# A change to a kernel

A Trainium2 kernel in Tile. Each change is traced through the code before it is run; then its result is given, and at the end why.

## The inputs

From the reference program:

~~~python
D_MODEL = 1024
BATCH = 1
SEQ = 512
DEPTH = 2
HG_HEADS = 4
HG_DK = 128
HG_DV = 128
HG_CHUNK = 64
HG_QK = HG_HEADS * HG_DK
HG_W = HG_HEADS * HG_DV
SG_GROUPS = 4
SG_CHUNK = 128
SG_W = 512
SG_GW = SG_W // SG_GROUPS
AT_QHEADS = 8
AT_KVHEADS = 2
AT_HD = 64
AT_WINDOW = 128
AT_BLOCK = 128
AT_W = AT_QHEADS * AT_HD
AT_KVW = AT_KVHEADS * AT_HD
ROPE_THETA = 10000.0
N_BRANCH = 3
EPS = 1e-6
N_IN = 3 * HG_QK + 2 * HG_W + 3 * SG_W + 2 * AT_W + 2 * AT_KVW + N_BRANCH * D_MODEL
kernel_name = 'hybrid_hgrn2_gmlp_swa_gated_block'
_drawn_inputs = setup_inputs
def setup_inputs(seed: int = 0) -> dict:
    key = jax.random.key(seed)
    ks = jax.random.split(key, 16)
    f32 = jnp.float32
    nrm = lambda k, shape, scale: jax.random.normal(k, shape, f32) * scale
    return {
        'x': jax.random.normal(ks[0], (BATCH, SEQ, D_MODEL), f32),
        'w_in': nrm(ks[1], (DEPTH, D_MODEL, N_IN), D_MODEL ** -0.5),
        'norm_gain': 1.0 + nrm(ks[2], (DEPTH, D_MODEL), 0.02),
        'lb_logits': nrm(ks[3], (DEPTH, 2 * HG_QK), 1.0),
        'hg_norm_gain': 1.0 + nrm(ks[4], (DEPTH, HG_HEADS, HG_DV), 0.02),
        'sg_ln_gain': 1.0 + nrm(ks[5], (DEPTH, SG_W), 0.02),
        'sg_ln_bias': nrm(ks[6], (DEPTH, SG_W), 0.02),
        'w_spatial': nrm(ks[7], (DEPTH, SG_GROUPS, SG_CHUNK, SG_CHUNK), SG_CHUNK ** -0.5),
        'b_spatial': 1.0 + nrm(ks[8], (DEPTH, SG_GROUPS, SG_CHUNK), 0.02),
        'q_norm_gain': 1.0 + nrm(ks[9], (DEPTH, AT_HD), 0.02),
        'k_norm_gain': 1.0 + nrm(ks[10], (DEPTH, AT_HD), 0.02),
        'sink_logits': nrm(ks[11], (DEPTH, AT_QHEADS), 0.5),
        'w_branch_a': nrm(ks[12], (DEPTH, HG_W, D_MODEL), HG_W ** -0.5),
        'w_branch_b': nrm(ks[13], (DEPTH, SG_W, D_MODEL), SG_W ** -0.5),
        'w_branch_c': nrm(ks[14], (DEPTH, AT_W, D_MODEL), AT_W ** -0.5),
        'w_out': nrm(ks[15], (DEPTH, D_MODEL, D_MODEL), D_MODEL ** -0.5),
    }
def setup_inputs(seed=0):
    import zlib
    import numpy as np
    out = dict(_drawn_inputs(seed))
    spreads = {}
    factors = {'hg_norm_gain': 6.476,
     'sg_ln_gain': 8.0,
     'sg_ln_bias': 8.0,
     'b_spatial': 8.0,
     'q_norm_gain': 8.0,
     'k_norm_gain': 8.0,
     'sink_logits': 8.0}
    for name, (base, spread) in spreads.items():
        noise = np.random.default_rng([zlib.crc32(name.encode()), seed]).standard_normal(out[name].shape)
        drawn = base * np.exp(spread * noise) if base else spread * noise
        out[name] = __import__('jax').numpy.asarray(drawn.astype(out[name].dtype))
    for name, factor in factors.items():
        out[name] = (out[name] * factor).astype(out[name].dtype)
    return out
~~~

## The kernel

This version passes the check below.

~~~python
import numpy as np
import concourse.bass as bass
from concourse import mybir
from concourse.masks import make_identity
F32 = mybir.dt.float32
F32R = mybir.dt.float32r
I32 = mybir.dt.int32
AF = mybir.ActivationFunctionType
ALU = mybir.AluOpType
AX = mybir.AxisListType.X
PSUM = bass.MemoryType.PSUM
P = 128
D = 1024
T = 512
L = 2
NT = T // P
KT = D // P
H = 4
EPS = 1e-6
NEG = -3.0e38
GC1 = 0.044715
GC2 = 2.0 * 0.7978845608028654
C_QA, C_FF, C_FB, C_IA, C_ZA = 0, 512, 1024, 1536, 2048
C_UB, C_VB, C_ZB = 2560, 3072, 3584
C_QC, C_KV, C_ZC = 4096, 4608, 4864
C_GA, C_GB, C_GC = 5376, 6400, 7424
R_LNG, R_LNB, R_BS, R_GQ, R_GQS, R_GK, R_GKS, R_SINK, R_LEN = 0, 512, 1024, 1536, 1600, 1664, 1728, 1792, 1800
V_LB, V_HG, V_LEN = 0, 16, 24
def weight_plan():
    plan = []
    def nat(c):
        plan.append(("n", c, 0))
        plan.append(("n", c, 1))
    for c in (C_QC, C_QC + 256):
        nat(c)
    for g in range(2):
        plan.append(("z", g))
    nat(C_KV)
    for g in range(2, 4):
        plan.append(("z", g))
    for c in (C_IA, C_IA + 256):
        nat(c)
    for h in range(H):
        for c in (C_QA, C_FF, C_FB, C_ZA):
            plan.append(("t", c + P * h))
    for br, cg in ((2, C_GC), (0, C_GA), (1, C_GB)):
        if br == 0:
            nat(C_VB)
            nat(C_VB + 256)
            for g in range(4):
                plan.append(("t", C_UB + P * g))
                plan.append(("t", C_ZB + P * g))
        for j in range(KT):
            plan.append(("t", cg + P * j))
            if j % 2 == 0:
                plan.append(("b", br, j))
    for u in range(4):
        plan.append(("o", u, 0))
        plan.append(("o", u, 1))
    return plan
PLAN = weight_plan()
NW = len(PLAN)
def pack_weights(w_in, wa, wb, wc, wo):
    out = np.empty((L * NW, P, 1024), w_in.dtype)
    for l in range(L):
        wi = w_in[l].reshape(KT, P, -1)
        wcp = wc[l].reshape(2, 4, 64, D).transpose(1, 0, 2, 3)
        br = [w.reshape(4, P, D) for w in (wa[l], wb[l], wcp)]
        w2 = wo[l].reshape(KT, P, D)
        for i, it in enumerate(PLAN):
            if it[0] == "t":
                blk = wi[:, :, it[1] : it[1] + P]
            elif it[0] == "z":
                g = C_ZC + it[1] * 64
                blk = np.concatenate([wi[:, :, g : g + 64], wi[:, :, g + 256 : g + 320]], axis=2)
            elif it[0] == "n":
                blk = wi[4 * it[2] : 4 * it[2] + 4, :, it[1] : it[1] + 256]
            elif it[0] == "b":
                w = br[it[1]]
                j = it[2]
                blk = np.concatenate([w[:, :, j * P : (j + 1) * P], w[:, :, (j + 1) * P : (j + 2) * P]], axis=0)
            else:
                blk = w2[4 * it[2] : 4 * it[2] + 4, :, it[1] * 256 : it[1] * 256 + 256]
            out[l * NW + i] = blk.transpose(1, 0, 2).reshape(P, 1024)
    return out
def custom(tile, off, dims):
    a = tile[:]
    return bass.AP(a.tensor, a.offset + off, [list(a.ap[0])] + [list(d) for d in dims])
def hybrid_kernel(tc, x, wpk, brow, gainb, pvec, wsp, trig, amask, imask, out):
    nc = tc.nc
    from contextlib import ExitStack
    with ExitStack() as es:
        cp = es.enter_context(tc.tile_pool(name="const", bufs=1))
        wp = es.enter_context(tc.tile_pool(name="wts", bufs=4))
        sb = es.enter_context(tc.tile_pool(name="work", bufs=2))
        pp = es.enter_context(tc.tile_pool(name="psum", bufs=3, space=PSUM))
        dp = es.enter_context(tc.tile_pool(name="spill", bufs=1, space=bass.MemoryType.DRAM))
        build(nc, tc, cp, wp, sb, pp, dp, x, wpk, brow, gainb, pvec, wsp, trig, amask, imask, out)
N_RAW, N_HI, N_LO = 4, 4, 4
N_M4, N_T2, N_PM, N_PS = 19, 8, 3, 5
def build(nc, tc, cp, wp, sb, pp, dp, x, wpk, brow, gainb, pvec, wsp, trig, amask, imask, out):
    V, S, G, E = nc.vector, nc.scalar, nc.gpsimd, nc.tensor
    cnt = [0]
    def nm(s):
        cnt[0] += 1
        return f"{s}_{cnt[0]}"
    def m4(shape=(P, 1024), dt=F32):
        return sb.tile(list(shape), dt, name=nm("m4"), tag="m4", bufs=N_M4)
    def t2(shape=(P, 512), dt=F32):
        return sb.tile(list(shape), dt, name=nm("t2"), tag="t2", bufs=N_T2)
    def small(n):
        return sb.tile([P, n], F32, name=nm("sm"), tag="small", bufs=24)
    def ps_main(shape=(P, 512)):
        return pp.tile(list(shape), F32, name=nm("pm"), tag="pm", bufs=N_PM)
    def ps_side(shape=(P, 512), dt=F32):
        return pp.tile(list(shape), dt, name=nm("ps"), tag="ps", bufs=N_PS)
    wstate = {"loaded": 0, "conv": 0}
    raws, his, los = {}, {}, {}
    def w_load_to(i):
        while wstate["loaded"] < min(i, L * NW):
            k = wstate["loaded"]
            t = wp.tile([P, 1024], F32, name=nm("wr"), tag="wr", bufs=N_RAW)
            pin(nc.sync.dma_start(t, wpk[k]))
            raws[k] = t
            wstate["loaded"] += 1
    def w_conv_to(i, order=None):
        while wstate["conv"] < min(i, L * NW):
            k = wstate["conv"]
            w_load_to(k + 1)
            r = raws.pop(k)
            hi = wp.tile([P, 1024], F32R, name=nm("wh"), tag="wh", bufs=N_HI)
            lo = wp.tile([P, 1024], F32R, name=nm("wl"), tag="wl", bufs=N_LO)
            split(r, hi, lo, order)
            his[k], los[k] = hi, lo
            wstate["conv"] += 1
    def split(src, hi_dst, lo_dst, order=None):
        a = S.copy(hi_dst, src)
        b = V.tensor_tensor(lo_dst, src, hi_dst.bitcast(F32), ALU.subtract)
        if order is not None:
            order(a)
            order(b)
    pin = tc.keep_in_program_order
    wi = [0]
    def w_next():
        i = wi[0]
        wi[0] += 1
        w_conv_to(i + 1)
        return his[i], los[i]
    def w_ahead(n):
        w_conv_to(wi[0] + n)
        w_load_to(wi[0] + n + N_RAW)
    def x_tile(src, tb):
        t = m4()
        pin(nc.sync.dma_start(t, src[tb * P : (tb + 1) * P, :]))
        return t
    def load_gain(l):
        t = m4()
        pin(nc.sync.dma_start(t, gainb[l].partition_broadcast(P)))
        return t
    xt = [x_tile(x, 0)]
    w_load_to(1)
    gain = load_gain(0)
    w_load_to(2)
    xt += [x_tile(x, tb) for tb in range(1, NT)]
    x1 = dp.tile([T, D], F32, name="x1")
    touch = small(1)
    V.memset(touch, 0.0)
    S.activation(touch, touch, AF.Sigmoid)
    ident = cp.tile([P, P], F32, name="ident")
    make_identity(nc, ident)
    identr = cp.tile([P, P], F32R, name="identr")
    V.tensor_copy(identr, ident)
    warm = ps_side()
    for _ in range(32):
        E.matmul(warm[:, :P], ident, ident, start=True, stop=True)
    def rstd(ss, n, scale, eng):
        v, y, a = small(n), small(n), small(n)
        eng.tensor_scalar(v, ss, scale, EPS, ALU.mult, ALU.add)
        eng.tensor_scalar(y.bitcast(I32), v.bitcast(I32), -0.5, float(0x5F3759DF), ALU.mult, ALU.add)
        eng.tensor_scalar_mul(v, v, -0.5)
        for _ in range(3):
            eng.tensor_tensor(a, y, y, ALU.mult)
            eng.tensor_tensor(a, a, v, ALU.mult)
            eng.scalar_tensor_tensor(y, a, 1.5, y, ALU.add, ALU.mult)
        return y
    def rope_row(l):
        rr = cp.tile([P, R_LEN - R_GQ], F32, name=nm("rr"), tag="rr", bufs=1)
        pin(nc.sync.dma_start(rr, brow[l, R_GQ:].partition_broadcast(P)))
        return rr
    def rope_tables(rr):
        tabs = cp.tile([P, 4, NT, 64], F32, name=nm("tabs"), tag="tabs", bufs=1)
        for i, sc in enumerate((0.125, 0.125, 1.0, 1.0)):
            gb = rr[:, 64 * i : 64 * i + 64].unsqueeze(1).broadcast_to((P, NT, 64))
            pin(V.scalar_tensor_tensor(tabs[:, i], trg[:, i % 2], sc, gb, ALU.mult, ALU.mult))
        return tabs
    def gate_consts(l, eng):
        br = cp.tile([P, R_GQ], F32, name=nm("br"), tag="br", bufs=1)
        eng.dma_start(br, brow[l, :R_GQ].partition_broadcast(P))
        ws = cp.tile([P, 4, P], F32, name=nm("ws"), tag="ws", bufs=1)
        eng.dma_start(ws, wsp[l])
        return br, ws
    class Prelude:
        def __init__(self, gain):
            self.gain = gain
            self.xs = {}
            self.r = {}
            self.hth = sb.tile([P, KT, T], F32R, name=nm("hth"), tag="hth", bufs=1)
            self.htl = sb.tile([P, KT, T], F32R, name=nm("htl"), tag="htl", bufs=1)
        def stats(self, tbs, eng, order=None):
            n = len(tbs)
            ss = small(n)
            for i, tb in enumerate(tbs):
                self.xs[tb] = m4()
                a = S.activation(self.xs[tb], xt[tb], AF.Square, accum_out=ss[:, i : i + 1])
                if order is not None:
                    order(a)
            r = rstd(ss, n, 1.0 / D, eng)
            for i, tb in enumerate(tbs):
                self.r[tb] = r[:, i : i + 1]
        def scale(self, tbs):
            for tb in tbs:
                V.scalar_tensor_tensor(self.xs[tb], xt[tb], self.r[tb], self.gain, ALU.mult, ALU.mult)
        def turn(self, tb, order=None):
            for half in range(2):
                pt = ps_side((P, 4, P))
                for k in range(4):
                    kk = half * 4 + k
                    E.transpose(pt[:, k, :], self.xs[tb][:, kk * P : (kk + 1) * P], ident)
                ks, ts = slice(4 * half, 4 * half + 4), slice(tb * P, (tb + 1) * P)
                split(pt, self.hth[:, ks, ts], self.htl[:, ks, ts], order)
    pre = Prelude(gain)
    pre.stats([0], V, pin)
    w_conv_to(1, pin)
    pre.scale([0])
    w_conv_to(2, pin)
    pre.stats([1], V, pin)
    pre.turn(0, pin)
    pre.scale([1])
    w_conv_to(3, pin)
    pre.turn(1, pin)
    w_conv_to(4, pin)
    pre.stats([2, 3], V, pin)
    trg = cp.tile([P, 2, NT, 64], F32, name="trg")
    pin(nc.sync.dma_start(trg, trig))
    rr = rope_row(0)
    w_load_to(N_RAW)
    am = cp.tile([P, 3 * P], F32, name="am")
    nc.sync.dma_start(am, amask)
    im = cp.tile([P, 5, 32], I32, name="im")
    nc.sync.dma_start(im, imask)
    pvc = cp.tile([P, V_LEN], F32, name="pvc")
    nc.sync.dma_start(pvc, pvec)
    lb = cp.tile([P, L, 8], F32, name="lb")
    oml = cp.tile([P, L, 8], F32, name="oml")
    def lower_bounds():
        lg = pvc[:, V_LB : V_LB + 16].rearrange("p (l c) -> p l c", l=L)
        mx = small(8)
        V.tensor_tensor(mx, lg[:, 0, :], lg[:, 1, :], ALU.max)
        ex = cp.tile([P, L, 8], F32, name="ex")
        for l in range(L):
            V.tensor_tensor(ex[:, l, :], lg[:, l, :], mx, ALU.subtract)
        S.activation(ex, ex, AF.Exp)
        den = small(8)
        V.tensor_tensor(den, ex[:, 0, :], ex[:, 1, :], ALU.add)
        rden = small(8)
        V.reciprocal(rden, den)
        for l in range(L):
            V.tensor_tensor(ex[:, l, :], ex[:, l, :], rden, ALU.mult)
        V.tensor_tensor(lb[:, 0, :], ex[:, 0, :], ex[:, 0, :], ALU.subtract)
        cs = small(8)
        V.tensor_tensor(cs, ex[:, 0, :], ex[:, 1, :], ALU.add)
        V.tensor_tensor(lb[:, 1, :], cs, ex[:, 0, :], ALU.subtract)
        V.tensor_scalar_max(lb, lb, 0.0)
        V.tensor_scalar(oml, lb, -1.0, 1.0, ALU.mult, ALU.add)
    def nat_pair(units, hth, htl, pair, mid=None):
        po = ps_main((P, 2, 256))
        for k in range(2):
            if k == 1 and mid is not None:
                mid()
            tb = 2 * pair + k
            n = 0
            for kt in range(8):
                wh, wl = units[kt // 4]
                o = (kt % 4) * 256
                lh = hth(kt, tb)
                ll = htl(kt, tb)
                for a, b in ((lh, wh), (ll, wh), (lh, wl)):
                    E.matmul(po[:, k, :], a, b[:, o : o + 256], start=n == 0, stop=n == 23)
                    n += 1
        return po
    def t_block(wh, wl, o, mvh, mvl, nk, mid=None):
        po = ps_main()
        n = 0
        for kt in range(nk):
            if kt == nk // 2 and mid is not None:
                mid()
            a = wh[:, o + kt * P : o + (kt + 1) * P]
            b = wl[:, o + kt * P : o + (kt + 1) * P]
            for s, m in ((a, mvh(kt)), (a, mvl(kt)), (b, mvh(kt))):
                E.matmul(po, s, m, start=n == 0, stop=n == 3 * nk - 1)
                n += 1
        return po
    sides = []
    credit = [0.0]
    turn = [0]
    WIDTH = 2
    def step(waiting):
        act = [g for g in sides[:WIDTH] if g not in waiting]
        if not act:
            return None
        turn[0] += 1
        g = act[turn[0] % len(act)]
        try:
            c = next(g)
        except StopIteration:
            sides.remove(g)
            return 0.0
        if c is None:
            waiting.append(g)
            return 0.0
        return c
    def advance(us):
        credit[0] += us
        waiting = []
        while sides and credit[0] > 0:
            c = step(waiting)
            if c is None:
                break
            credit[0] -= c
        credit[0] = min(credit[0], 2.0 * us if sides else 0.0)
    def flush(upto=()):
        while sides and (not upto or any(u in sides for u in upto)):
            step([])
        credit[0] = min(credit[0], 0.0)
    for l in range(L):
        hth, htl = pre.hth, pre.htl
        hg = pvc[:, V_HG + 4 * l : V_HG + 4 * l + 4]
        def hnat(t):
            return lambda kt, tb: t[:, kt, tb * P : (tb + 1) * P]
        def htok(t):
            return lambda kt: t[:, kt, :]
        hN = (hnat(hth), hnat(htl))
        hT = (htok(hth), htok(htl))
        def yget(ts):
            return lambda kt: ts[kt // 2][:, kt % 2, :]
        def ytiles():
            return [m4((P, 2, T), F32R) for _ in range(2)], [m4((P, 2, T), F32R) for _ in range(2)]
        def between(us, extra):
            if extra is not None:
                extra()
            advance(us)
        def nat_units(handlers, us, mids=()):
            n = len(handlers)
            u = []
            for pair in range(2):
                for i in range(n):
                    if pair == 0:
                        u.append((w_next(), w_next()))
                    extra = mids[i] if pair == 0 and i < len(mids) else None
                    po = nat_pair(u[i], *hN, pair, lambda: between(us, extra))
                    if pair == 1:
                        w_ahead(i + 1)
                    handlers[i](pair, po)
                    advance(us)
        def main_t():
            po = t_block(*w_next(), 0, *hT, KT, lambda: advance(2.6))
            w_ahead(1)
            return po
        qt = [None] * NT
        ktt = []
        vC = t2((P, NT, P))
        def norm_rope(src, nh, it, pair):
            w = 2 * nh * 64
            s4 = src.rearrange("p b (h d) -> p b h d", d=64)
            sq, a, b = t2(), t2(), t2()
            S.activation(sq[:, :w].rearrange("p (b n) -> p b n", b=2), src, AF.Square)
            a4 = a[:, :w].rearrange("p (b h d) -> p b h d", b=2, d=64)
            b4 = b[:, :w].rearrange("p (b h d) -> p b h d", b=2, d=64)
            tC = tabs[0][:, it, 2 * pair : 2 * pair + 2, :].unsqueeze(2).broadcast_to((P, 2, nh, 64))
            tS = tabs[0][:, it + 1, 2 * pair : 2 * pair + 2, :].unsqueeze(2).broadcast_to((P, 2, nh, 64))
            V.tensor_tensor(a4, s4, tC, ALU.mult)
            V.tensor_tensor(b4[:, :, :, 0:32], s4[:, :, :, 32:64], tS[:, :, :, 0:32], ALU.mult)
            V.tensor_tensor(b4[:, :, :, 32:64], s4[:, :, :, 0:32], tS[:, :, :, 32:64], ALU.mult)
            ss = small(2 * nh)
            V.tensor_reduce(ss, sq[:, :w].rearrange("p (h d) -> p h d", d=64), AX, ALU.add)
            V.tensor_tensor(a[:, :w], a[:, :w], b[:, :w], ALU.add)
            r = rstd(ss, 2 * nh, 1.0 / 64, V)
            return a[:, :w].rearrange("p (h d) -> p h d", d=64), r.unsqueeze(2).broadcast_to((P, 2 * nh, 64))
        def rope_q(u, pair, po):
            q8, r = norm_rope(po, 4, 0, pair)
            yield 3.0
            yield None
            V.tensor_tensor(q8, q8, r, ALU.mult)
            qn = m4((P, 8, P), F32R)
            split(q8, qn[:, :, 0:64], qn[:, :, 64:128])
            yield None
            yield None
            yield None
            yield None
            yield None
            yield None
            for k in range(2):
                tb = 2 * pair + k
                if qt[tb] is None:
                    qt[tb] = m4((P, 8, P), F32R)
                pt = ps_side((P, 4, P), F32R)
                for i in range(4):
                    E.transpose(pt[:, i, :], qn[:, 4 * k + i, :], identr)
                S.copy(qt[tb][:, 4 * u : 4 * u + 4, :], pt.bitcast(F32))
            yield 0.5
        def rope_k(pair, po):
            S.copy(vC[:, 2 * pair : 2 * pair + 2, :], po[:, :, 128:256])
            k4, r = norm_rope(po[:, :, 0:128], 2, 2, pair)
            yield 1.5
            yield None
            V.tensor_tensor(k4, k4, r, ALU.mult)
            k8 = k4.unsqueeze(2).broadcast_to((P, 4, 2, 64))
            kn = m4((P, 2, 4, 2, 64), F32R)
            split(k8, kn[:, 0], kn[:, 1])
            yield None
            yield None
            if not ktt:
                ktt.extend((m4((P, 2, T), F32R), m4((P, 2, T), F32R)))
            for hl in range(2):
                pt = ps_side((P, 4, P), F32R)
                for i in range(4):
                    E.transpose(pt[:, i, :], kn[:, hl, i].rearrange("p a d -> p (a d)"), identr)
                dst = ktt[hl][:, :, 2 * pair * P : 2 * (pair + 1) * P].rearrange("p h (b t) -> p b h t", b=2)
                S.copy(dst, pt.bitcast(F32).rearrange("p (b h) t -> p b h t", b=2))
            yield 0.5
        def begin(g):
            next(g)
            sides.append(g)
        def do_q(u):
            return lambda pair, po: begin(rope_q(u, pair, po))
        def do_kv(pair, po):
            begin(rope_k(pair, po))
        def attention(qb):
            k0, k1 = max(qb - 1, 0), min(qb + 2, NT)
            nkb = k1 - k0
            nk = nkb * P
            off = (k0 - qb + 1) * P
            rc, dn, mxs, m, esk = small(8), small(8), small(8), small(8), small(8)
            sms = []
            for h in range(8):
                g = h // 4
                if h % 2 == 0:
                    sm2 = m4((P, 2, nk))
                sms.append(sm2[:, h % 2, :])
                sp = ps_side()
                E.matmul(sp[:, :nk], qt[qb][:, h, :], ktt[0][:, g, k0 * P : k1 * P], start=True, stop=False)
                E.matmul(sp[:, :nk], qt[qb][:, h, :], ktt[1][:, g, k0 * P : k1 * P], start=False, stop=True)
                V.tensor_tensor_reduce(
                    sms[h], sp[:, :nk], am[:, off : off + nk], 1.0, NEG, ALU.add, ALU.max, mxs[:, h : h + 1]
                )
                yield 0.5
                if h == 3:
                    yield None
            V.tensor_tensor(m, mxs, sink, ALU.max)
            V.tensor_tensor(esk, sink, m, ALU.subtract)
            V.tensor_scalar_mul(m, m, -1.0)
            for h in range(8):
                S.activation(sms[h], sms[h], AF.Exp, bias=m[:, h : h + 1], accum_out=dn[:, h : h + 1])
            S.activation(esk, esk, AF.Exp)
            V.tensor_tensor(dn, dn, esk, ALU.add)
            V.reciprocal(rc, dn)
            yield 0.5
            yield None
            for h in range(8):
                V.tensor_scalar_mul(sms[h], sms[h], rc[:, h : h + 1])
            yield 2.0
            yield None
            po = ps_side((P, 4, P))
            pes = {}
            for kb in range(nkb + 1):
                if kb < nkb:
                    for g in range(2):
                        pt = ps_side((P, 4, P))
                        for i in range(4):
                            E.transpose(pt[:, i, :], sms[4 * g + i][:, kb * P : (kb + 1) * P], ident)
                        pes[kb, g] = t2((P, 4, P))
                        S.copy(pes[kb, g], pt)
                if kb > 0:
                    for g in range(2):
                        E.matmul(
                            po[64 * g : 64 * g + 64],
                            vC[:, k0 + kb - 1, 64 * g : 64 * g + 64],
                            pes[kb - 1, g],
                            start=kb == 1,
                            stop=kb == nkb,
                            tile_position=(0, 64 * g),
                        )
                yield 0.0
                yield None
            o = t2((P, 4, P))
            qs = slice(qb * P, (qb + 1) * P)
            for i in range(2):
                V.tensor_tensor(o[:, 2 * i : 2 * i + 2], po[:, 2 * i : 2 * i + 2], szc[i][:, :, qs], ALU.mult)
                split(o[:, 2 * i : 2 * i + 2], yCh[i][:, :, qs], yCl[i][:, :, qs])
            yield 1.5
        def rest_of_prelude():
            for tb in (2, 3):
                pre.turn(tb)
        def second_half():
            pre.scale([2, 3])
            tabs.append(rope_tables(rr))
        tabs = []
        sink = rr[:, R_SINK - R_GQ : R_SINK - R_GQ + 8]
        nat_units([do_q(0), do_q(1)], 2.6, (second_half, rest_of_prelude))
        szc = [m4((P, 2, T)) for _ in range(2)]
        for g in range(4):
            if g == 2:
                nat_units([do_kv], 2.6)
                if l == 0:
                    lower_bounds()
            po = main_t()
            sg = t2()
            S.activation(sg, po, AF.Sigmoid)
            V.tensor_tensor(szc[g // 2][:, g % 2, :], po, sg, ALU.mult)
            advance(2.6)
        flush()
        yCh, yCl = ytiles()
        att = [attention(qb) for qb in range(NT)]
        sides.extend(att)
        vA = [m4((P, 2, 512)) for _ in range(2)]
        def do_ia(u):
            def f(pair, po):
                S.copy(vA[pair][:, :, u * 256 : (u + 1) * 256], po)
            return f
        nat_units([do_ia(0), do_ia(1)], 2.6)
        yAh, yAl = ytiles()
        br, ws = gate_consts(l, nc.sync)
        def gates(po, d, h, ff, kd):
            sf, sk = t2(), t2()
            S.activation(sf, po, AF.Sigmoid)
            S.activation(sk, po, AF.Sigmoid, scale=-1.0)
            c = 4 * d + h
            o, b = oml[:, l, c : c + 1], lb[:, l, c : c + 1]
            V.tensor_scalar(ff[:, 1 - d, :], sf, o, b, ALU.mult, ALU.add)
            V.tensor_scalar_mul(kd[:, d, :], sk, o)
        def gla(h, q, ff, kd, sz):
            ksum = t2()
            V.tensor_tensor(ksum, kd[:, 0, :], kd[:, 1, :], ALU.add)
            qd = m4((P, 2, T))
            V.tensor_tensor(qd, ff, q.unsqueeze(1).broadcast_to((P, 2, T)), ALU.mult)
            cb = ps_side((P, 4, 4, 32))
            pc = sb.tile([P, 4, 32], F32, name=nm("pc"), tag="pc", bufs=2)
            pm = m4((P, 4, 256))
            def q_op(t0, m):
                if m < 32:
                    return custom(qd, t0, ([2 * m, 16 // m], [T + m, 2], [1, m]))
                return qd[:, (t0 // m) & 1, t0 : t0 + min(m, P)]
            def k_mix(m):
                kx = t2()
                S.copy(
                    kx.rearrange("p (g b m) -> p g b m", b=2, m=m), custom(kd, 0, ([2 * m, nb // 2], [T + m, 2], [1, m]))
                )
                return kx
            def k_op(t0, m):
                return kd[:, (t0 // m) & 1, t0 : t0 + min(m, P)]
            def compact(slot, kk, qq):
                for j in range(16):
                    p0 = 32 * (j % 4)
                    E.matmul(
                        cb[p0 : p0 + 32, slot, j // 4, :], kk(32 * j), qq(32 * j),
                        start=True, stop=True, tile_position=(0, p0),
                    )
            def diag_dst(off, n):
                return custom(pm, off, ([512, 2], [384, 2], [1, n]))
            m, lvl, nb = 1, 0, T
            kx = k_mix(m)
            yield 1.5
            yield None
            compact(0, lambda t: ksum[:, t : t + 32], lambda t: q[:, t : t + 32])
            V.tensor_copy(pc, cb[:, 0])
            while m < 256:
                if m <= 8:
                    slot = (lvl + 1) % 4
                    compact(slot, lambda t: kx[:, t : t + 32], lambda t: q_op(t, m))
                    V.copy_predicated(pc, im[:, lvl, :].unsqueeze(1).broadcast_to((P, 4, 32)), cb[:, slot])
                elif m <= 32:
                    if m == 16:
                        dg = ps_side((P, 4, P))
                    for j in range(16):
                        jq = j if m == 16 else j ^ 1
                        p0, f0 = 32 * (j % 4), 32 * (jq % 4)
                        E.matmul(
                            dg[p0 : p0 + 32, j // 4, f0 : f0 + 32],
                            kx[:, 32 * j : 32 * j + 32] if m == 16 else k_op(32 * j, m),
                            q_op(32 * jq, m),
                            start=True, stop=True, tile_position=(0, p0),
                        )
                elif m == 64:
                    for j in range(8):
                        p0, f0 = 64 * (j % 2), 64 * ((j ^ 1) % 2)
                        E.matmul(
                            dg[p0 : p0 + 64, j // 2, f0 : f0 + 64], k_op(64 * j, m), q_op(64 * (j ^ 1), m),
                            start=True, stop=True, tile_position=(0, p0),
                        )
                    S.copy(diag_dst(0, P), dg.rearrange("p (a b) t -> p a b t", a=2))
                    for qu in range(4):
                        pr = slice(32 * qu, 32 * qu + 32)
                        V.copy_predicated(
                            diag_dst(32 * qu, 32)[pr],
                            im[pr, 4, :].unsqueeze(1).unsqueeze(1).broadcast_to((32, 2, 2, 32)),
                            pc[pr].rearrange("p (a b) t -> p a b t", a=2),
                        )
                else:
                    l128 = ps_side((P, 4, P))
                    for c in range(4):
                        E.matmul(l128[:, c, :], k_op(P * c, m), q_op(P * (c ^ 1), m), start=True, stop=True)
                    S.copy(
                        custom(pm, 128, ([512, 2], [128, 2], [1, P])), l128.rearrange("p (a b) t -> p a b t", a=2)
                    )
                ng = nb // 2
                fv = ff.rearrange("p s (g b) -> p s g b", b=2)
                for side in range(2):
                    for t, d in ((qd, side), (kd, 1 - side)):
                        v = t[:, side, :].rearrange("p (g b m) -> p g b m", b=2, m=m)[:, :, side, :]
                        f = fv[:, d, :, 1 - side]
                        V.tensor_tensor(v, v, f.unsqueeze(2).broadcast_to((P, ng, m)), ALU.mult)
                if m < 128:
                    ffn = sb.tile([P, 2, ng], F32, name=nm("f2"), tag="f2", bufs=2)
                    V.tensor_tensor(ffn, fv[:, :, :, 0], fv[:, :, :, 1], ALU.mult)
                    ff = ffn
                m *= 2
                nb //= 2
                lvl += 1
                if m <= 16:
                    kx = k_mix(m)
                yield 1.8
                yield None
            kt = ps_side((P, 4, P))
            for c in range(4):
                E.transpose(kt[:, c, :], k_op(P * c, m), ident)
            kts = t2((P, 4, P))
            S.copy(kts, kt)
            yield None
            st = ps_side((P, 2, P))
            for hf in range(2):
                for c in range(2):
                    E.matmul(
                        st[:, hf, :], kts[:, 2 * hf + c, :], vA[hf][:, c, h * P : (h + 1) * P], start=c == 0, stop=c == 1
                    )
            sts = t2((P, 2, P))
            S.copy(sts, st)
            yield None
            po = ps_side((P, 4, P))
            for t in range(4):
                hf = t // 2
                for c in range(2):
                    E.matmul(
                        po[:, t, :],
                        pm[:, 2 * hf + c, (t % 2) * P : (t % 2 + 1) * P],
                        vA[hf][:, c, h * P : (h + 1) * P],
                        start=c == 0,
                        stop=False,
                    )
                E.matmul(po[:, t, :], q_op(P * t, m), sts[:, 1 - hf, :], start=False, stop=True)
            y = t2((P, 4, P))
            S.activation(y, po, AF.Square)
            ss = small(4)
            V.tensor_reduce(ss, y, AX, ALU.add)
            r = rstd(ss, 4, 1.0 / P, V)
            yield 0.7
            yield None
            yield None
            V.tensor_tensor(y, po, r.unsqueeze(2).broadcast_to((P, 4, P)), ALU.mult)
            yield 0.7
            yield None
            pt = ps_side()
            for t in range(4):
                E.transpose(pt[:, t * P : (t + 1) * P], y[:, t, :], ident)
            yf = t2()
            V.tensor_tensor(yf, pt, sz, ALU.mult)
            split(yf, yAh[h // 2][:, h % 2, :], yAl[h // 2][:, h % 2, :])
            yield 1.5
        glas = []
        for h in range(H):
            po = main_t()
            q = sb.tile([P, T], F32, name=nm("q"), tag="q", bufs=2)
            S.copy(q, po)
            advance(2.6)
            ff, kd = m4((P, 2, T)), m4((P, 2, T))
            for d in range(2):
                po = main_t()
                gates(po, d, h, ff, kd)
                advance(2.6)
            po = main_t()
            sz = sb.tile([P, T], F32, name=nm("sz"), tag="sz", bufs=2)
            S.activation(sz, po, AF.Sigmoid)
            V.scalar_tensor_tensor(sz, po, hg[:, h : h + 1], sz, ALU.mult, ALU.mult)
            g = gla(h, q, ff, kd, sz)
            glas.append(g)
            sides.append(g)
            advance(2.6)
        acc = []
        def merge(yh, yl, fn):
            pend = None
            for j in range(KT):
                po = main_t()
                sg = t2()
                S.activation(sg, po, AF.Sigmoid)
                if j % 2 == 0:
                    pend = w_next()
                advance(2.6)
                po = t_block(*pend, (j % 2) * 512, yget(yh), yget(yl), 4)
                w_ahead(1)
                fn(j, po, sg)
                advance(2.6)
        def acc_c(j, po, sg):
            if j % 2 == 0:
                acc.append(m4((P, 2, T)))
            V.tensor_tensor(acc[j // 2][:, j % 2, :], po, sg, ALU.mult)
        def acc_a(j, po, sg):
            V.tensor_tensor(sg, po, sg, ALU.mult)
            a = acc[j // 2][:, j % 2, :]
            V.tensor_tensor(a, a, sg, ALU.add)
        flush(att)
        merge(yCh, yCl, acc_c)
        vg = [m4((P, 2, 512)) for _ in range(2)]
        uz = []
        yBh, yBl = ytiles()
        def gelu(po, dst, tmp):
            S.activation(tmp, po, AF.Square)
            V.tensor_scalar(tmp, tmp, GC1, 1.0, ALU.mult, ALU.add)
            V.tensor_tensor(tmp, po, tmp, ALU.mult)
            S.activation(tmp, tmp, AF.Sigmoid, scale=GC2)
            V.tensor_tensor(dst, po, tmp, ALU.mult)
        def do_vb(u):
            def f(pair, po):
                tmp = t2((P, 2, 256))
                gelu(po, vg[pair][:, :, u * 256 : (u + 1) * 256], tmp)
            return f
        nat_units([do_vb(0), do_vb(1)], 2.6)
        def ln_v():
            mv = small(8)
            mv2 = mv.rearrange("p (n c) -> p n c", c=2)
            for n in range(NT):
                st = small(6)
                V.bn_stats(st, vg[n // 2][:, n % 2, :])
                V.bn_aggr(mv2[:, n, :], st)
            r = rstd(mv2[:, :, 1], NT, 1.0, V)
            yield 2.5
            yield None
            for n in range(NT):
                v = vg[n // 2][:, n % 2, :]
                V.tensor_scalar(v, v, mv2[:, n, 0:1], r[:, n : n + 1], ALU.subtract, ALU.mult)
                V.tensor_tensor(v, v, br[:, R_LNG : R_LNG + 512], ALU.mult)
                V.tensor_tensor(v, v, br[:, R_LNB : R_LNB + 512], ALU.add)
                yield 1.5
        def spatial(g):
            po = ps_side((P, 4, P))
            for n in range(NT):
                E.matmul(po[:, n, :], vg[n // 2][:, n % 2, g * P : (g + 1) * P], ws[:, g, :], start=True, stop=True)
            y = t2((P, 4, P))
            bs = br[:, R_BS + g * P : R_BS + (g + 1) * P].unsqueeze(1).broadcast_to((P, 4, P))
            V.tensor_tensor(y, po, bs, ALU.add)
            yf = y.rearrange("p n t -> p (n t)")
            u = uz[g // 2][:, g % 2, :]
            V.tensor_tensor(yf, yf, u, ALU.mult)
            split(yf, yBh[g // 2][:, g % 2, :], yBl[g // 2][:, g % 2, :])
            yield 2.0
        lnv = ln_v()
        sides.append(lnv)
        spat = []
        for g in range(4):
            if g % 2 == 0:
                uz.append(m4((P, 2, T)))
            po = main_t()
            u = uz[g // 2][:, g % 2, :]
            tmp = t2()
            gelu(po, u, tmp)
            advance(2.6)
            po = main_t()
            tmp = t2()
            S.activation(tmp, po, AF.Sigmoid)
            V.tensor_tensor(tmp, po, tmp, ALU.mult)
            V.tensor_tensor(u, u, tmp, ALU.mult)
            advance(2.6)
        flush([lnv] + glas)
        for g in range(4):
            sides.append(spatial(g))
        merge(yAh, yAl, acc_a)
        flush()
        mgh, mgl = [], []
        def acc_b(j, po, sg):
            if j % 2 == 0:
                mgh.append(m4((P, 2, T), F32R))
                mgl.append(m4((P, 2, T), F32R))
            V.tensor_tensor(sg, po, sg, ALU.mult)
            a = acc[j // 2][:, j % 2, :]
            V.tensor_tensor(a, a, sg, ALU.add)
            split(a, mgh[j // 2][:, j % 2, :], mgl[j // 2][:, j % 2, :])
        merge(yBh, yBl, acc_b)
        def mnat(ts):
            return lambda kt, tb: ts[kt // 2][:, kt % 2, tb * P : (tb + 1) * P]
        xt = [x_tile(x if l == 0 else x1, tb) for tb in range(NT)]
        more = l + 1 < L
        if more:
            rr = rope_row(l + 1)
            pre = Prelude(load_gain(l + 1))
        mN = (mnat(mgh), mnat(mgl))
        def out_pair(un, u, pair, mid=None):
            po = nat_pair(un, *mN, pair, mid)
            for k in range(2):
                tb = 2 * pair + k
                xv = xt[tb][:, u * 256 : (u + 1) * 256]
                V.tensor_tensor(xv, xv, po[:, k, :], ALU.add)
                if not more:
                    S.dma_start(out[tb * P : (tb + 1) * P, u * 256 : (u + 1) * 256], xv)
                elif u == 3:
                    S.dma_start(x1[tb * P : (tb + 1) * P, :], xt[tb])
            if more and u == 3:
                pre.stats([2 * pair, 2 * pair + 1], V)
        for u in range(2):
            un = (w_next(), w_next())
            out_pair(un, u, 0)
            out_pair(un, u, 1)
            w_ahead(2)
        un = [(w_next(), w_next()) for _ in range(2)]
        out_pair(un[0], 2, 0)
        out_pair(un[1], 3, 0)
        out_pair(un[0], 2, 1, (lambda: pre.scale([0, 1])) if more else None)
        w_ahead(1)
        def first_turns():
            pre.turn(0)
            pre.turn(1)
        out_pair(un[1], 3, 1, first_turns if more else None)
        w_ahead(2)
def host_arrays(inputs):
    a = {k: np.asarray(v) for k, v in inputs.items()}
    ct = np.ascontiguousarray
    f = a["x"].dtype
    arrays = {}
    arrays["x"] = ct(a["x"].reshape(T, D))
    arrays["wpk"] = pack_weights(a["w_in"], a["w_branch_a"], a["w_branch_b"], a["w_branch_c"], a["w_out"])
    def swap(g):
        return np.concatenate([g[:, 32:], g[:, :32]], axis=1)
    qg, kg = a["q_norm_gain"], a["k_norm_gain"]
    arrays["brow"] = ct(
        np.concatenate(
            [
                a["sg_ln_gain"],
                a["sg_ln_bias"],
                a["b_spatial"].reshape(L, 512),
                qg,
                swap(qg),
                kg,
                swap(kg),
                a["sink_logits"],
            ],
            axis=1,
        )
    )
    arrays["gainb"] = ct(a["norm_gain"])
    lbl = a["lb_logits"].reshape(L, 8, P).transpose(2, 0, 1).reshape(P, 16)
    hgt = a["hg_norm_gain"].transpose(2, 0, 1).reshape(P, 8)
    arrays["pvec"] = ct(np.concatenate([lbl, hgt], axis=1))
    arrays["wsp"] = ct(a["w_spatial"].transpose(0, 3, 1, 2))
    half = 32
    inv = (10000.0 ** (-np.arange(half, dtype=np.float64) / half)).astype(np.float32)
    ang = np.arange(T, dtype=np.float32)[:, None] * inv[None, :]
    c = np.cos(ang.astype(np.float64)).astype(np.float32)
    s = np.sin(ang.astype(np.float64)).astype(np.float32)
    cc = np.concatenate([c, c], axis=1).reshape(NT, P, 64).transpose(1, 0, 2)
    sn = np.concatenate([-s, s], axis=1).reshape(NT, P, 64).transpose(1, 0, 2)
    arrays["trig"] = ct(np.stack([cc, sn], axis=1))
    qi, ki = np.arange(P)[:, None], np.arange(P)[None, :]
    arrays["amask"] = ct(
        np.concatenate(
            [np.where(ki >= qi, 0.0, NEG), np.zeros((P, P)), np.where(ki <= qi, 0.0, NEG)], axis=1
        ).astype(np.float32)
    )
    si, ti = (np.arange(P) % 32)[:, None], np.arange(32)[None, :]
    xr = si ^ ti
    masks = [(xr >= m) & (xr < 2 * m) for m in (1, 2, 4, 8)] + [xr < 16]
    arrays["imask"] = ct(np.stack(masks, axis=1).astype(np.int32))
    assert arrays["x"].dtype == f
    return arrays
NAMES = ["x", "wpk", "brow", "gainb", "pvec", "wsp", "trig", "amask", "imask"]
def kernel(**inputs):
    import concourse.bacc as bacc
    import concourse.tile as tile
    from concourse.bass_utils import run_bass_kernel_spmd
    arrays = host_arrays(inputs)
    nc = bacc.Bacc("TRN2", target_bir_lowering=False, num_devices=1)
    args = [
        nc.dram_tensor(f"in_{n}", arrays[n].shape, mybir.dt.from_np(arrays[n].dtype), kind="ExternalInput").ap()
        for n in NAMES
    ]
    out = nc.dram_tensor("out_0_dram", (T, D), F32, kind="ExternalOutput").ap()
    with tile.TileContext(nc) as tc:
        hybrid_kernel(tc, *args, out)
    r = run_bass_kernel_spmd(nc, [{f"in_{n}": arrays[n] for n in NAMES}], core_ids=[0])
    return r.results[0]["out_0_dram"].reshape(1, T, D)
~~~

## The check

Each version is built for the chip and then run in the instruction-level simulator with its race detector on. The run must end, and the outputs must be finite and agree with the reference within bounds. A version can fail by a data race, a semaphore race, a deadlock, NaN or inf, wrong values, a read of memory that it has not written, or a refusal by the build. The simulator fills memory that was never written with NaN and refuses most reads of bytes that still belong to an earlier tile. Tile gives a tile its slot at its first write; tiles of one tag take their slots in the order in which the code first writes them, while other ready work may be reordered; a deadlock over slots is found when the kernel is built.

## Change 1, to the kernel above

~~~diff
--- before.py
+++ after.py
@@ -173,15 +173,15 @@
     warm = ps_side()
     for _ in range(32):
         E.matmul(warm[:, :P], ident, ident, start=True, stop=True)
-    def rstd(ss, n, scale, eng):
+    def rstd(ss, n, scale, eng, order=lambda ins: None):
         v, y, a = small(n), small(n), small(n)
-        eng.tensor_scalar(v, ss, scale, EPS, ALU.mult, ALU.add)
-        eng.tensor_scalar(y.bitcast(I32), v.bitcast(I32), -0.5, float(0x5F3759DF), ALU.mult, ALU.add)
-        eng.tensor_scalar_mul(v, v, -0.5)
+        order(eng.tensor_scalar(v, ss, scale, EPS, ALU.mult, ALU.add))
+        order(eng.tensor_scalar(y.bitcast(I32), v.bitcast(I32), -0.5, float(0x5F3759DF), ALU.mult, ALU.add))
+        order(eng.tensor_scalar_mul(v, v, -0.5))
         for _ in range(3):
-            eng.tensor_tensor(a, y, y, ALU.mult)
-            eng.tensor_tensor(a, a, v, ALU.mult)
-            eng.scalar_tensor_tensor(y, a, 1.5, y, ALU.add, ALU.mult)
+            order(eng.tensor_tensor(a, y, y, ALU.mult))
+            order(eng.tensor_tensor(a, a, v, ALU.mult))
+            order(eng.scalar_tensor_tensor(y, a, 1.5, y, ALU.add, ALU.mult))
         return y
     def rope_row(l):
         rr = cp.tile([P, R_LEN - R_GQ], F32, name=nm("rr"), tag="rr", bufs=1)
@@ -206,7 +206,7 @@
             self.r = {}
             self.hth = sb.tile([P, KT, T], F32R, name=nm("hth"), tag="hth", bufs=1)
             self.htl = sb.tile([P, KT, T], F32R, name=nm("htl"), tag="htl", bufs=1)
-        def stats(self, tbs, eng, order=None):
+        def stats(self, tbs, eng, order=None, order2=lambda ins: None):
             n = len(tbs)
             ss = small(n)
             for i, tb in enumerate(tbs):
@@ -214,12 +214,12 @@
                 a = S.activation(self.xs[tb], xt[tb], AF.Square, accum_out=ss[:, i : i + 1])
                 if order is not None:
                     order(a)
-            r = rstd(ss, n, 1.0 / D, eng)
+            r = rstd(ss, n, 1.0 / D, eng, order2)
             for i, tb in enumerate(tbs):
                 self.r[tb] = r[:, i : i + 1]
-        def scale(self, tbs):
+        def scale(self, tbs, order=lambda ins: None):
             for tb in tbs:
-                V.scalar_tensor_tensor(self.xs[tb], xt[tb], self.r[tb], self.gain, ALU.mult, ALU.mult)
+                order(V.scalar_tensor_tensor(self.xs[tb], xt[tb], self.r[tb], self.gain, ALU.mult, ALU.mult))
         def turn(self, tb, order=None):
             for half in range(2):
                 pt = ps_side((P, 4, P))
@@ -332,7 +332,9 @@
         while sides and (not upto or any(u in sides for u in upto)):
             step([])
         credit[0] = min(credit[0], 0.0)
+    tabs = []
     for l in range(L):
+        more = l + 1 < L
         hth, htl = pre.hth, pre.htl
         hg = pvc[:, V_HG + 4 * l : V_HG + 4 * l + 4]
         def hnat(t):
@@ -470,6 +472,7 @@
                 V.tensor_scalar_mul(sms[h], sms[h], rc[:, h : h + 1])
             yield 2.0
             yield None
+            yield None
             po = ps_side((P, 4, P))
             pes = {}
             for kb in range(nkb + 1):
@@ -502,9 +505,9 @@
             for tb in (2, 3):
                 pre.turn(tb)
         def second_half():
-            pre.scale([2, 3])
-            tabs.append(rope_tables(rr))
-        tabs = []
+            pre.scale([2, 3], pin)
+            if not tabs:
+                tabs.append(rope_tables(rr))
         sink = rr[:, R_SINK - R_GQ : R_SINK - R_GQ + 8]
         nat_units([do_q(0), do_q(1)], 2.6, (second_half, rest_of_prelude))
         szc = [m4((P, 2, T)) for _ in range(2)]
@@ -763,6 +766,9 @@
             yield 2.0
         lnv = ln_v()
         sides.append(lnv)
+        if more:
+            rr = rope_row(l + 1)
+            tabs[0] = rope_tables(rr)
         spat = []
         for g in range(4):
             if g % 2 == 0:
@@ -796,9 +802,7 @@
         def mnat(ts):
             return lambda kt, tb: ts[kt // 2][:, kt % 2, tb * P : (tb + 1) * P]
         xt = [x_tile(x if l == 0 else x1, tb) for tb in range(NT)]
-        more = l + 1 < L
         if more:
-            rr = rope_row(l + 1)
             pre = Prelude(load_gain(l + 1))
         mN = (mnat(mgh), mnat(mgl))
         def out_pair(un, u, pair, mid=None):
@@ -806,13 +810,13 @@
             for k in range(2):
                 tb = 2 * pair + k
                 xv = xt[tb][:, u * 256 : (u + 1) * 256]
-                V.tensor_tensor(xv, xv, po[:, k, :], ALU.add)
+                pin(V.tensor_tensor(xv, xv, po[:, k, :], ALU.add))
                 if not more:
                     S.dma_start(out[tb * P : (tb + 1) * P, u * 256 : (u + 1) * 256], xv)
                 elif u == 3:
                     S.dma_start(x1[tb * P : (tb + 1) * P, :], xt[tb])
             if more and u == 3:
-                pre.stats([2 * pair, 2 * pair + 1], V)
+                pre.stats([2 * pair, 2 * pair + 1], V, None, pin)
         for u in range(2):
             un = (w_next(), w_next())
             out_pair(un, u, 0)
@@ -821,7 +825,7 @@
         un = [(w_next(), w_next()) for _ in range(2)]
         out_pair(un[0], 2, 0)
         out_pair(un[1], 3, 0)
-        out_pair(un[0], 2, 1, (lambda: pre.scale([0, 1])) if more else None)
+        out_pair(un[0], 2, 1, (lambda: pre.scale([0, 1], pin)) if more else None)
         w_ahead(1)
         def first_turns():
             pre.turn(0)
~~~

### Trace

1. The diff, hunk by hunk.
- `rstd` gains `order`; its twelve VectorE instructions can be pinned. Tag `small`, no new tiles.
- `Prelude.stats` gains `order2`, passed to `rstd`.
- `Prelude.scale` gains `order` on the write of `self.xs[tb]` (tag `m4`).
- `tabs = []` moves out of the layer loop; `more` is set at the loop top.
- `attention` gains one `yield None` before `po = ps_side((P, 4, P))`. This moves trace order for tags `ps`, `t2`, `m4`.
- `second_half` pins `pre.scale([2, 3])` and builds the tables only `if not tabs`.
- After `sides.append(lnv)`: `rr = rope_row(l + 1)` and `tabs[0] = rope_tables(rr)`. Tags `rr` and `tabs`, both `bufs=1`.
- The later `rope_row` call and `more` line are removed.
- `out_pair` pins the residual add and the `rstd` of `pre.stats`.
- `pre.scale([0, 1])` is pinned.

2. Does every layer read its own tables? Layer 0: `tabs` is empty, `second_half` runs as `mids[0]` inside `nat_pair` for pair 0, i 0, before `handlers[0]`, so `tabs[0]` exists when `norm_rope` first reads it. It is built from `rr = rope_row(0)`. Later in layer 0 `more` is true, and `tabs[0]` becomes the table from `brow[1]`. Layer 1: `if not tabs` is false, and `norm_rope` reads `tabs[0]`, the layer 1 table. `more` is false, so nothing is rebuilt. All four `tabs[:, i]` are written by the loop in `rope_tables` before any read.

3. Does rebinding `rr` early change `sink`? `sink = rr[:, R_SINK - R_GQ : ...]` is evaluated once per layer near the top: offset 1792 − 1536 = 256, columns 256..263 of 264. In layer 0 it is an access pattern on the old tile. Its readers are the two lines in `attention`, `V.tensor_tensor(m, mxs, sink, ALU.max)` and `esk`. `flush(att)` loops until no `att` generator remains in `sides`, and it stands before `merge(yCh, ...)` and before `lnv`. All `sink` reads are therefore traced before the new DMA. Layer 1 takes `sink` from the layer 1 tile.

4. Can the one slot of `rr` or `tabs` deadlock? The new `rr` write needs the old tile released: readers are the layer 0 `rope_tables` and `sink`, all traced earlier. The new `tabs` write needs the last `norm_rope` read, traced before the `flush()` that follows the `szc` loop. The DMA is pinned with the weight loads on the sync queue. Loads traced after it wait for it, but attention's readers depend only on weights loaded earlier. The four pinned VectorE table instructions wait on `rr` and `trg`, both earlier. Every edge points backward in trace order.

5. Do the new pins form a cycle? The body of `tc.keep_in_program_order` is not printed; the name says it holds instructions in traced order. The pinned sequence at the end of layer 0 is: adds for (u0), (u1), (u2, pair 0), (u3, pair 0), `rstd` of tb 0,1, `scale([0, 1])` at the mid of (u2, pair 1), adds, adds for (u3, pair 1), `rstd` of tb 2,3, then `scale([2, 3])` in layer 1. Each consumes data traced before it: `r` from `stats`, `gain` from `load_gain`, `xt` from `x_tile`. An order equal to trace order adds no forward edge.

6. Slots those pinned instructions need. `m4` at that point: `mgh` and `mgl` 8, `xt` 4, `gain` 1, `xs` 4, total 17, with `acc` and `yBh`/`yBl` released once `acc_b` and the merge matmuls finish, which wait on nothing pinned later. 17 ≤ 19. `small`: `stats` takes 4 tiles a call, 8 in all, of 24. `pm`: each `po` is freed by its two adds, traced before the next `nat_pair`, 3 slots.

7. The extra `yield None`. In `step`, `None` puts the generator in `waiting` for the rest of that `advance`; in `flush` the list is fresh each step. The transposes and the `po` accumulation are traced one `advance` later. No data flow changes: `sms[h]` is scaled before, `vC`, `szc`, `yCh` are read or written after, as before. `WIDTH = 2` keeps at most two generators active.

8. Does the delay overflow `m4`? Attention now waits 4 + (nkb + 1) times: 7, 8, 8, 7 for qb 0..3, up from 6, 7, 7, 6. Each `nat_units` of two handlers gives 8 advances; each head gives 8. So `att[0]`, `att[1]` end near the close of the `do_ia` block or early in head 0, and `att[2]`, `att[3]` near the close of head 0 or early in head 1. Live `m4` in head 0: `szc` 2, `ktt` 2, `qt[2]`, `qt[3]` 2, `vA` 2, `yCh`/`yCl` 4, `sm2` 4 + 4, `ff`, `kd` 2, total 22 by plain addition.

9. That count exceeds `N_M4 = 19` and needs correcting. `qt[qb]` is freed after its sixteen score matmuls and `ktt` after those of `att[3]`. With both attentions fully scored the count is 2 + 2 + 4 + 8 = 16, plus `ff`, `kd` 18. At the last `sm2` of `att[3]` (h = 6), `ktt` and `qt[3]` are live: 16 + 3 = 19, and `ff`, `kd` on top depend on exact timing. `ff` is first written at `gates` after three advances of head 0, `kd` likewise. The score phase costs 0.5 × 8 per attention against a credit of 2.6 per advance, shared with the other generator. `att[2]` starts about advance 11 and `att[3]` about advance 12, and `att[3]` needs two or three advances to score. Overlap with `ff`/`kd` while `att[2]` holds its four `sm2` is possible. The `yCh`/`yCl` tiles are all four written by the end of `att[0]`. The peak lies between 19 and 21 in trace order. A true excess becomes a deadlock only if the blocked write precedes what frees a slot; `ktt` and `qt[3]` are freed after the score matmuls of `att[3]` h = 7. The exact credit arithmetic cannot be fixed here with certainty, so this stays a possible build deadlock, not a certain one.

10. `ps` and `t2`. Two attentions hold one `po` each plus up to two `pt` being copied, within 5. With a `gla` beside an attention: `cb`, `dg` or `l128`, attention `po`, transient `pt`: 4 to 5. `po` is now taken later, which shortens no margin by itself. `pes` tiles: up to 4 per attention, the older pair freed by matmuls traced in the same step; `vC` adds 1. With two attentions between steps: 2 + 2 + 1, plus 2 new, plus `sf`, `sk` short-lived.

11. PSUM flags are untouched: `start=kb == 1` per `g`, on partitions 0..63 and 64..127 of one bank. The Trainium skill, page PSUM — Partial Sum Buffer, states that groups in different quadrants of a bank are independent. `po` has its own tile, so interleaved matmuls do not clear its bits.

12. Weighing. No new operand, engine or space is introduced, and values match the earlier version. The riskiest new access is the early overwrite of the single `rr` and `tabs` slots, closed by `flush(att)` and `flush()`. The open risk is the `m4` peak of step 9, a possible slot deadlock. The forecast is a pass, with deadlock second.

Verdict before the run: it passes the check (chance of passing: 73 in 100).

### Result

The version deadlocked.

~~~text
DeadlockException: Deadlock detected!
Tile br_1047_6853 (needed by I-6854, InstDMACopy from kernel.py::198) is waiting for a slot of tag 'br' of pool 'const' (bufs=1); all of that tag's slots are held by br_233_1409.
Tile ws_1048_6855 (needed by I-6856, InstDMACopy from kernel.py::200) is waiting for a slot of tag 'ws' of pool 'const' (bufs=1); all of that tag's slots are held by ws_234_1411.
Tile f2_377_2214 (needed by I-2215, InstTensorTensor from kernel.py::627) is waiting for a slot of tag 'f2' of pool 'work' (bufs=2); all of that tag's slots are held by f2_373_2137, f2_375_2190.
Tile pm_424_2571 (needed by I-2572, InstMatmult from kernel.py::300) is waiting for a slot of tag 'pm' of pool 'psum' (bufs=3); all of that tag's slots are held by pm_387_2282, pm_400_2386, pm_417_2507.
Tile sz_422_2557 (needed by I-2558, InstActivation from kernel.py::694) is waiting for a slot of tag 'sz' of pool 'work' (bufs=2); all of that tag's slots are held by sz_308_1754, sz_365_2104.
Tile wh_475_2941 (needed by I-2943, InstTensorCopy from kernel.py::137) is waiting for a slot of tag 'wh' of pool 'wts' (bufs=4); all of that tag's slots are held by wh_419_2551, wh_435_2621, wh_454_2762, wh_464_2850.
Tile wr_477_2945 (needed by I-2946, InstDMACopy from kernel.py::123) is waiting for a slot of tag 'wr' of pool 'wts' (bufs=4); all of that tag's slots are held by wr_421_2555, wr_437_2625, wr_456_2766, wr_466_2854.
If the tiles on a line above must be live at the same time, raise bufs= for their tag or give some of them another tag.
  line 897, in kernel: with tile.TileContext(nc) as tc:
~~~

## Trying a fix

Tag `f2` has two slots. The numbering between the named tiles fits this order: `f2_373` comes from head 0's `gla` at m = 16, `f2_375` from head 1's at m = 1, and `f2_377` is head 0's at m = 32. Its writer reads `f2_373` as `ff`, so that tile cannot leave first; `f2_375` likewise stays until head 1 writes its successor. Two interleaved generators therefore need two old tiles plus one new. The added `yield None` in `attention` delays head 0's `gla` into head 1's. The waits on `pm`, `sz`, `wh` and `wr` likely follow from the stalled `gla`; layer 1's `br` and `ws` wait for layer 0's. A third `f2` slot supplies the missing one and keeps the new yield. `WIDTH = 2` bounds the active generators, so three suffice for every pair of heads.

~~~diff
--- before.py
+++ after.py
@@ -624,5 +624,5 @@
                         V.tensor_tensor(v, v, f.unsqueeze(2).broadcast_to((P, ng, m)), ALU.mult)
                 if m < 128:
-                    ffn = sb.tile([P, 2, ng], F32, name=nm("f2"), tag="f2", bufs=2)
+                    ffn = sb.tile([P, 2, ng], F32, name=nm("f2"), tag="f2", bufs=3)
                     V.tensor_tensor(ffn, fv[:, :, :, 0], fv[:, :, :, 1], ALU.mult)
                     ff = ffn
~~~

Two live `f2` tiles plus the one being written now fit, so either `gla` can move to its next level. The slot adds 2 KiB per partition, taking SBUF to roughly 206 of 208 KiB. Head 2's `sz` must wait for head 0's end, traced later, but that end needs no `sz` slot. The longer overlap could still expose a shortage in `m4`, `t2` or `ps`; recounted `m4` stays near 17 of 19. A pass is likely. Chance of passing: 77 in 100.

The patched version passed the check.

The run confirms that a third `f2` slot cures the build deadlock with the added `yield None` and every other hunk kept; the patched version was not run on a chip. It does not prove which hunk alone set the deadlock off, nor the level of each head, which the try infers from numbering. The patch adds no order and gives up 2 KiB per partition. The code shows no second place that must be mended.

## Why change 1 failed

The rule comes from the message and the code: tiles live together need that many slots, and a tile computed from its predecessor needs both. Before the change only pacing protected the two slots. A head had to trace its `m == 64` level before the next head's first `f2` write. The added wait likely removed that margin; that hunk alone was not run.

On a chip. The build stops while the instructions are being ordered, so no program exists and nothing reaches a chip.

The trace in hindsight. Step 7 closed the extra wait with "No data flow changes" and noted that "`WIDTH = 2` keeps at most two generators active". It never asked which two. Step 10 considered two attentions and "a `gla` beside an attention", and never two `gla` generators in their level loops. Step 1 named only `ps`, `t2` and `m4` as the tags whose trace order the extra wait moves, although it can also move when every `gla` runs. No step counted the tags `f2`, `pc`, `q` and `sz`, which only the heads use.

The printed `bufs=2` and the read of `fv` would have shown that one generator fills the tag at a write. One setup wait and eight level waits against eight advances per head show how thin the margin was.

The wait counts 7, 8, 8, 7 and the sums 17 and 22 recount correctly. Step 12 was wrong to name the `m4` peak as "the open risk": the message lists no `m4` tile, and the patched version keeps the same `m4` use and the extra `yield None`.

To carry over. When a change adds or moves a yield in interleaved generators, work out which generators can now be active together. For every tag they share, above all one whose new tile is computed from the previous tile of that tag, add the live tiles of both and the tile being written, and hold the sum against `bufs`.
